# A change to a kernel

A Trainium2 kernel in Tile. Each change is traced through the code before it is run; then its result is given, and at the end why.

## The inputs

From the reference program:

~~~python
D_MODEL = 1024
BATCH = 1
SEQ = 1024
DEPTH = 1
DEC_BATCH = 1
DEC_SEQ = 64
PAST_LEN = 256
CHUNK = 64
Q_BLOCK = 128
ATTN_WIDTH = D_MODEL // 2
LRU_WIDTH = D_MODEL - ATTN_WIDTH
HEAD_DIM = 64
N_ATTN_HEADS = ATTN_WIDTH // (2 * HEAD_DIM)
V_DIM = 2 * HEAD_DIM
LRU_BLOCKS = 8
LRU_BLOCK_W = LRU_WIDTH // LRU_BLOCKS
CONV_WIDTH = 4
LRU_C = 8.0
D_FF = 2816
NUM_BUCKETS = 32
MAX_DISTANCE = 128
IN_WIDTH = 3 * ATTN_WIDTH + 2 * LRU_WIDTH
EPS = 1e-6
NEG_INF = -1e30
kernel_name = "hymba_diffattn_rglru_macaron_stream"
~~~

The reference program's inputs, by name, type and shape:

~~~text
x_prompt: float32 [1, 1024, 1024]
x_sample: float32 [1, 64, 1024]
cache_k: float32 [1, 1, 256, 4, 2, 64]
cache_v: float32 [1, 1, 256, 4, 128]
state_lru: float32 [1, 1, 512]
state_conv: float32 [1, 1, 3, 512]
rel_bias: float32 [32, 4]
norm_ffn1: float32 [1, 1024]
ffn1_gate: float32 [1, 1024, 2816]
ffn1_up: float32 [1, 1024, 2816]
ffn1_down: float32 [1, 2816, 1024]
norm_mix: float32 [1, 1024]
w_in: float32 [1, 1024, 2560]
q_norm: float32 [1, 64]
k_norm: float32 [1, 64]
lambda_q1: float32 [1, 64]
lambda_k1: float32 [1, 64]
lambda_q2: float32 [1, 64]
lambda_k2: float32 [1, 64]
subln: float32 [1, 128]
conv_w: float32 [1, 4, 512]
conv_b: float32 [1, 512]
gate_a_w: float32 [1, 8, 64, 64]
gate_a_b: float32 [1, 512]
gate_x_w: float32 [1, 8, 64, 64]
gate_x_b: float32 [1, 512]
lru_L: float32 [1, 512]
lru_out_norm: float32 [1, 512]
w_out: float32 [1, 1024, 1024]
norm_ffn2: float32 [1, 1024]
ffn2_gate: float32 [1, 1024, 2816]
ffn2_up: float32 [1, 1024, 2816]
ffn2_down: float32 [1, 2816, 1024]
~~~

## The kernel

This version passes the check below.

~~~python
from contextlib import ExitStack
import concourse.bass as bass
import concourse.tile as tile
from concourse import mybir
F32 = mybir.dt.float32
F32R = mybir.dt.float32r
I32 = mybir.dt.int32
AF = mybir.ActivationFunctionType
OP = mybir.AluOpType
PSUM = bass.MemoryType.PSUM
DRAM = bass.MemoryType.DRAM
D = 1024
NP_ = 1024
NS = 64
T = NP_ + NS
NT = 9
DFF = 2816
NF = DFF // 128
PAST = 256
KEYS = NP_ + PAST + NS
CH = [(0, 384), (384, 384), (768, 320)]
EPS = 1e-6
NBUCK = 32
LRU_POOL = True
LO_POOL = "r"
QBUF = 4
BRATE = 0.2
B0 = 12
AFILL = (7,)
LAST = (8, 0, 1, 2, 3, 4, 5, 6, 7)
RSQRT_MAGIC = float(0x5F3759DF)
def rows(t):
    return 128 if t < 8 else NS
def build(tc, I, O):
    nc = tc.nc
    V, S, PE, G, SP = nc.vector, nc.scalar, nc.tensor, nc.gpsimd, nc.sync
    class Pool:
        def __init__(self, name, bufs=1, **k):
            self.cm = tc.tile_pool(name=name, bufs=bufs, **k)
            self.p = self.cm.__enter__()
        def tile(self, shape, dt=F32, *, tag, bufs=None):
            kw = {"bufs": bufs} if bufs else {}
            return self.p.tile(shape, dt, name=tag, tag=tag, **kw)
        def close(self):
            self.cm.__exit__(None, None, None)
    def left(name, bufs=1, **k):
        return Pool(name, bufs, side="left", reuse_waits="tile", **k)
    def right(name, bufs=1, **k):
        return Pool(name, bufs, side="right", reuse_waits="tile", **k)
    const = left("const")
    st = left("st", 4)
    wraw = left("wraw", 2)
    whl = left("whl", 6)
    dram = Pool("dram", 1, space=DRAM)
    psum = {}
    def psum_main():
        psum["pg"] = Pool("pg", 6, space=PSUM, reuse_waits="tile")
        psum["pd"] = Pool("pd", 2, space=PSUM, reuse_waits="tile")
    def psum_main_close():
        psum.pop("pd").close()
        psum.pop("pg").close()
    def pg():
        return psum["pg"].tile([128, 512], tag="pg")
    def pd():
        return psum["pd"].tile([128, 512], tag="pd")
    xd = dram.tile([T, D], tag="xd")
    kd = dram.tile([4, 2, 128, KEYS], tag="kd")
    qd = dram.tile([4, 2, 128, T], tag="qd")
    vd = dram.tile([T, 512], tag="vd")
    od = dram.tile([T, 512], tag="od")
    bd = dram.tile([4, 128, 384], tag="bd")
    def bits(ap):
        return ap.bitcast(F32)
    def split(raw, hi, lo, eng=None):
        S.copy(out=hi, in_=raw)
        (eng or V).tensor_tensor(out=lo, in0=raw, in1=bits(hi), op=OP.subtract)
    order = []
    for f in range(NF):
        order += [("g1", f), ("u1", f)]
        if f % 2 == 0 and f >= 2:
            order += [("d1", f - 2), ("d1", f - 1)]
    order += [("d1", NF - 2), ("d1", NF - 1)]
    order += [("r", j) for j in range(8)]
    order += [(p, j) for p in "kqv" for j in range(4)]
    order += [("o", j) for j in (4, 5, 6, 7, 0, 1, 2, 3)]
    for f in range(NF):
        order += [("g2", f), ("u2", f)]
        if f % 2 == 0 and f >= 2:
            order += [("d2", f - 2), ("d2", f - 1)]
    order += [("d2", NF - 2), ("d2", NF - 1)]
    order.reverse()
    srcs = {
        "g1": I["g1"], "u1": I["u1"], "d1": I["d1"], "g2": I["g2"], "u2": I["u2"], "d2": I["d2"],
        "r": I["wr"], "k": I["wk"], "q": I["wq"], "v": I["wv"], "o": I["wo"],
    }
    units = {}
    def refill(n=6, eng=None):
        eng = eng or (G if order and order[-1][0] in LO_POOL else V)
        while order and len(units) < n:
            key = order.pop()
            r = wraw.tile([128, D], tag="wr")
            SP.dma_start(r, srcs[key[0]][key[1]])
            h = whl.tile([128, 2, D], F32R, tag="wh")
            split(r, h[:, 0], h[:, 1], eng)
            units[key] = h
    def newton(ms, y, t):
        V.tensor_scalar(out=y.bitcast(I32), in0=ms.bitcast(I32), scalar1=1, scalar2=None,
                        op0=OP.logical_shift_right)
        V.tensor_scalar(out=y.bitcast(I32), in0=y.bitcast(I32), scalar1=-1.0, scalar2=RSQRT_MAGIC,
                        op0=OP.mult, op1=OP.add)
        for _ in range(3):
            V.tensor_tensor(out=t, in0=y, in1=y, op=OP.mult)
            V.scalar_tensor_tensor(out=t, in0=t, scalar=-0.5, in1=ms, op0=OP.mult, op1=OP.mult)
            V.scalar_tensor_tensor(out=y, in0=t, scalar=1.5, in1=y, op0=OP.add, op1=OP.mult)
    def rstd(sums, n, w, count):
        b = 4 if w <= 8 else 1
        ms = st.tile([128, w], tag=f"ms{w}", bufs=b)
        y = st.tile([128, w], tag=f"y{w}", bufs=b)
        t = st.tile([128, w], tag=f"t{w}", bufs=b)
        V.tensor_scalar(out=ms[:n], in0=sums, scalar1=1.0 / count, scalar2=EPS, op0=OP.mult, op1=OP.add)
        newton(ms[:n], y[:n], t[:n])
        return y
    def rstd_act(sums, n, w, count):
        b = 4 if w <= 8 else 1
        ms = st.tile([128, w], tag=f"ms{w}", bufs=b)
        y = st.tile([128, w], tag=f"y{w}", bufs=b)
        t = st.tile([128, w], tag=f"t{w}", bufs=b)
        S.activation(out=y[:n], in_=sums, func=AF.Sqrt, scale=1.0 / count, bias=eps[:n])
        V.tensor_scalar(out=ms[:n], in0=sums, scalar1=1.0 / count, scalar2=EPS, op0=OP.mult, op1=OP.add)
        V.reciprocal(out=y[:n], in_=y[:n])
        V.tensor_tensor(out=t[:n], in0=y[:n], in1=y[:n], op=OP.mult)
        V.scalar_tensor_tensor(out=t[:n], in0=t[:n], scalar=-0.5, in1=ms[:n], op0=OP.mult, op1=OP.mult)
        V.scalar_tensor_tensor(out=y[:n], in0=t[:n], scalar=1.5, in1=y[:n], op0=OP.add, op1=OP.mult)
        return y
    ident = const.tile([128, 128], tag="ident")
    eps = const.tile([128, 1], tag="eps")
    V.memset(eps, EPS)
    warm = const.tile([128, 1], tag="warm")
    S.activation(out=warm, in_=eps, func=AF.Sqrt)
    def norm_pre(t, x, np_, gbc):
        n = rows(t)
        xs = np_.tile([128, D], tag="xs", bufs=2)
        s = st.tile([128, 2], tag="ssum")
        for d in range(2):
            ds = slice(d * 512, d * 512 + 512)
            sq = np_.tile([128, 512], tag="sqj", bufs=1)
            S.activation(out=sq[:n], in_=x[:n, t, ds], func=AF.Square, accum_out=s[:n, d:d + 1])
        V.tensor_tensor(out=s[:n, 0:1], in0=s[:n, 0:1], in1=s[:n, 1:2], op=OP.add)
        y = rstd_act(s[:n, 0:1], n, 1, D)
        for d in range(2):
            ds = slice(d * 512, d * 512 + 512)
            V.scalar_tensor_tensor(out=xs[:n, ds], in0=x[:n, t, ds], scalar=y[:n], in1=gbc[d][:n],
                                   op0=OP.mult, op1=OP.mult)
        return xs
    def norm_post(t, xs, xh, xl):
        n = rows(t)
        for j in range(2):
            p = pg().rearrange("p (k n) -> p k n", k=4)
            for k in range(4):
                c = 4 * j + k
                PE.transpose(out=p[:, k, :n], in_=xs[:n, c * 128:(c + 1) * 128], identity=ident[:n, :n])
            ks, ts = slice(4 * j, 4 * j + 4), slice(t * 128, t * 128 + n)
            split(p[:, :, :n], xh[:, ks, ts], xl[:, ks, ts])
    PASSES = ((0, 0), (0, 1), (1, 0))
    def proj_t(w, x2, c):
        p = pg()
        o, n = CH[c]
        w = w.rearrange("p a (k f) -> p a k f", k=8)
        for i, (k, a, b) in enumerate([(k, a, b) for k in range(8) for a, b in PASSES]):
            PE.matmul(p[:, :n], w[:, a, k, :], x2[b][:, k, o:o + n], start=i == 0, stop=i == 23)
        return p[:, :n]
    def new_xn(pool):
        return (pool.tile([128, 8, T], F32R, tag="xh"), pool.tile([128, 8, T], F32R, tag="xl"))
    def ffn(tag, x, x2, hp, sp, start, done):
        hts = {}
        def step(f, c):
            g = proj_t(units[f"g{tag}", f], x2, c)
            u = proj_t(units[f"u{tag}", f], x2, c)
            o, n = CH[c]
            if f not in hts:
                hts[f] = hp.tile([128, 2 * T], F32R, tag="h")
            h = hts[f]
            s = sp.tile([128, 384], tag="s")
            S.activation(out=s[:, :n], in_=g, func=AF.Silu)
            hf = sp.tile([128, 384], tag="hf", bufs=1)
            V.tensor_tensor(out=hf[:, :n], in0=u, in1=s[:, :n], op=OP.mult)
            S.copy(out=h[:, o:o + n], in_=hf[:, :n])
            m = min(n, NP_ - o)
            V.tensor_tensor(out=h[:, T + NS + o:T + NS + o + m], in0=hf[:, :m], in1=bits(h[:, o:o + m]),
                            op=OP.subtract)
            if m < n:
                V.tensor_tensor(out=h[:, T:T + NS], in0=hf[:, m:n], in1=bits(h[:, NP_:T]), op=OP.subtract)
            if c == 2:
                del units[f"g{tag}", f], units[f"u{tag}", f]
        def down(fs, last=False, alt=False):
            ws = [units[f"d{tag}", f] for f in fs]
            hs = [hts.pop(f) for f in fs]
            for t in LAST if last else range(NT):
                for d in range(2):
                    ds = slice(d * 512, d * 512 + 512)
                    p = pg() if alt and t % 2 else pd()
                    if t < 8:
                        seq = [(h[:, o + t * 128:o + t * 128 + 128], w[:, a, ds])
                               for h, w in zip(hs, ws) for o, a in ((0, 0), (0, 1), (T + NS, 0))]
                    else:
                        seq = [(h[:, NP_:NP_ + 128], w[:, a, ds]) for h, w in zip(hs, ws) for a in (0, 1)]
                    for i, (l, r) in enumerate(seq):
                        PE.matmul(p, l, r, start=i == 0, stop=i == len(seq) - 1)
                    V.scalar_tensor_tensor(out=x[:, t, ds], in0=p, scalar=0.5, in1=x[:, t, ds],
                                           op0=OP.mult, op1=OP.add)
                if last:
                    done(t)
            for f in fs:
                del units[f"d{tag}", f]
        start(step)
        refill()
        for f in range(2, NF):
            for c in range(3):
                step(f, c)
            refill()
            if f == NF - 2:
                down([f - 2], alt=True)
                refill()
            elif f == NF - 1:
                down([f - 2], alt=True)
                refill()
            elif f % 2 == 0:
                down([f - 2, f - 1])
                refill()
        down([NF - 2, NF - 1], True)
        refill()
    def join_halves(x):
        for d in range(2):
            ds = slice(d * 512, d * 512 + 512)
            p = pd()
            PE.matmul(p[:NS], twice, x[:, 8, ds], start=True, stop=True)
            S.copy(out=x[:NS, 8, ds], in_=p[:NS])
    def load_gain(np_, name):
        g = np_.tile([128, D], tag="gbc", bufs=1)
        SP.dma_start(g, I[name].broadcast_to([128, D]))
        return g[:, :512], g[:, 512:]
    psum_main()
    x1p = right("x1")
    x = x1p.tile([128, NT, D], tag="x")
    xnp = left("xn")
    np1 = left("np1")
    x2 = new_xn(xnp)
    def load_x(t):
        SP.dma_start(x[:rows(t), t, :], I["x"][t * 128:t * 128 + rows(t), :])
    load_x(0)
    load_x(1)
    grow = np1.tile([128, D], tag="gbc", bufs=1)[:1]
    SP.dma_start(grow, I["n1"])
    SP.dma_start(ident, I["ident"])
    load_x(2)
    sp = left("s1", 2)
    one = sp.tile([128, 384], tag="hf", bufs=1)[:1, :128]
    V.memset(one, 1.0)
    gbc = []
    for d in range(2):
        p = pd()
        PE.matmul(p, one, grow[:, d * 512:d * 512 + 512], start=True, stop=True)
        gbc.append(p)
    twice = const.tile([128, NS], tag="twice")
    cv = const.tile([128, 4, 13], tag="cv")
    qg = const.tile([128, 1], tag="qg")
    kg = const.tile([128, 64], tag="kg")
    sg = const.tile([128, 1], tag="sg")
    ones = const.tile([128, 1], tag="ones")
    nlam = const.tile([128, 1], tag="nlam")
    spc = const.tile([128, 4], tag="spc")
    def consts():
        G.memset(x[NS:128, 8, :], 0.0)
        G.tensor_tensor(out=twice, in0=ident[:, 0:NS], in1=ident[:, NS:128], op=OP.add)
        SP.dma_start(cv, I["cv"])
        SP.dma_start(qg, I["qg"])
        V.tensor_scalar(out=qg, in0=qg, scalar1=-0.125, scalar2=None, op0=OP.mult)
        SP.dma_start(kg, I["kg"].broadcast_to([128, 64]))
        SP.dma_start(sg, I["sg"])
        V.tensor_scalar(out=sg, in0=sg, scalar1=0.8, scalar2=None, op0=OP.mult)
        V.memset(ones, 1.0)
    hp = left("h1", 3)
    x2m = {"xs": {}, "ps": {}}
    def start1(step):
        xs = {}
        def pre(t):
            xs[t] = norm_pre(t, x, np1, gbc)
        def post(t):
            norm_post(t, xs.pop(t), *x2)
        pre(0)
        pre(1)
        post(0)
        pre(2)
        refill(2, G)
        for t in range(3, NT):
            load_x(t)
            if t == 4:
                refill(4, G)
        refill(6, G)
        consts()
        for t in range(1, NT):
            if t > 2:
                pre(t)
            if t > 1:
                post(t - 1)
            if t >= 3 and t % 3 == 0:
                step(0, t // 3 - 1)
            if t >= 3 and t % 3 == 2:
                step(1, t // 3 - 1)
        post(NT - 1)
        step(0, 2)
        step(1, 2)
    def done1(t):
        m = x2m
        i = LAST.index(t)
        def pre(t):
            n = rows(t)
            SP.dma_start(xd[t * 128:t * 128 + n, :], x[:n, t, :])
            m["xs"][t] = norm_pre(t, x, np1, m["gbc"])
        def post(t):
            norm_post(t, m["xs"].pop(t), *m["x2"])
        def m1(j):
            m["ps"][j] = proj_t(units["r", j], m["x2"], 0)
        if i == 0:
            m["gbc"] = load_gain(np1, "nm")
            m["x2"] = new_xn(xnp)
            return
        if i == 1:
            join_halves(x)
        if i >= 3:
            post(i - 3)
        pre(t)
        if i >= 6:
            m1(i - 6)
        if i == 8:
            post(6)
            pre(8)
            m1(3)
            post(7)
            post(8)
    ffn("1", x, x2, hp, sp, start1, done1)
    hp.close()
    sp.close()
    np1.close()
    x1p.close()
    x2 = x2m["x2"]
    tb = left("tb")
    lam = tb.tile([128, 4, 64], tag="lam")
    SP.dma_start(lam, I["lam"].broadcast_to([128, 256]).rearrange("p (a b) -> p a b", a=4))
    lp = tb.tile([128, 2, 64], tag="lp")
    V.tensor_tensor(out=lp, in0=lam[:, 0:4:2, :], in1=lam[:, 1:4:2, :], op=OP.mult)
    ls = tb.tile([128, 2], tag="ls")
    V.reduce_sum(out=ls, in_=lp, axis=mybir.AxisListType.X)
    le = tb.tile([128, 2], tag="le")
    S.activation(out=le, in_=ls, func=AF.Exp)
    V.tensor_tensor(out=nlam, in0=le[:, 1:2], in1=le[:, 0:1], op=OP.subtract)
    V.tensor_scalar(out=nlam, in0=nlam, scalar1=-0.2, scalar2=None, op0=OP.add)
    Lv = cv[:, :, 7]
    la = tb.tile([128, 4], tag="la")
    V.scalar_tensor_tensor(out=la, in0=Lv, scalar=-1.0, in1=Lv, op0=OP.mult, op1=OP.min)
    lz = tb.tile([128, 4], tag="lz")
    S.activation(out=lz, in_=la, func=AF.Exp)
    l2 = tb.tile([128, 4], tag="l2")
    V.tensor_scalar(out=l2, in0=lz, scalar1=2.0, scalar2=None, op0=OP.add)
    V.reciprocal(out=l2, in_=l2)
    lt_ = tb.tile([128, 4], tag="lt")
    V.tensor_tensor(out=lt_, in0=lz, in1=l2, op=OP.mult)
    lq = tb.tile([128, 4], tag="lq")
    V.tensor_tensor(out=lq, in0=lt_, in1=lt_, op=OP.mult)
    acc = tb.tile([128, 4], tag="acc")
    V.memset(acc, 1.0 / 17)
    for m in (15, 13, 11, 9, 7, 5, 3, 1):
        V.tensor_tensor(out=acc, in0=acc, in1=lq, op=OP.mult)
        V.tensor_scalar(out=acc, in0=acc, scalar1=1.0 / m, scalar2=None, op0=OP.add)
    V.scalar_tensor_tensor(out=acc, in0=acc, scalar=2.0, in1=lt_, op0=OP.mult, op1=OP.mult)
    V.tensor_scalar(out=la, in0=Lv, scalar1=-1.0, scalar2=0.0, op0=OP.mult, op1=OP.max)
    V.tensor_tensor(out=acc, in0=acc, in1=la, op=OP.add)
    V.tensor_scalar(out=spc, in0=acc, scalar1=8.0, scalar2=None, op0=OP.mult)
    nspc = const.tile([128, 4], tag="nspc")
    V.tensor_scalar(out=nspc, in0=acc, scalar1=-8.0, scalar2=None, op0=OP.mult)
    hot = tb.tile([NBUCK, 384], tag="hot")
    SP.dma_start(hot, I["hot"])
    rb = tb.tile([NBUCK, 4], tag="rb")
    SP.dma_start(rb, I["rel"])
    rbb = tb.tile([NBUCK, 4, 128], tag="rbb")
    V.tensor_copy(out=rbb, in_=rb.unsqueeze(2).to_broadcast([NBUCK, 4, 128]))
    for h in range(4):
        p = pd()
        PE.matmul(p[:, :384], rbb[:, h, :], hot, start=True, stop=True)
        bt = tb.tile([128, 384], tag="bt", bufs=2)
        S.copy(out=bt, in_=p[:, :384])
        SP.dma_start(bd[h], bt)
    tb.close()
    lrp = right("lr", 9)
    ltp = right("lt", 2)
    kst = right("kst")
    XW = 3 + NP_ + 3 + NS
    def slot(n, dt=F32):
        return lrp.tile([128, XW], dt, tag="L")[:, :n]
    xr = [slot(XW) for c in range(4)]
    gx = [slot(T) for c in range(4)]
    olo = {}
    for c in range(4):
        V.memset(xr[c][:, 0:3], 0.0)
        V.tensor_copy(out=xr[c][:, 3 + NP_:6 + NP_], in_=cv[:, c, 10:13])
    def evac(j, ci, p):
        c = j % 4
        o, n = CH[ci]
        m = min(n, NP_ - o)
        if j >= 4:
            S.activation(out=gx[c][:, o:o + n], in_=p, func=AF.Gelu_apprx_tanh)
            return
        S.copy(out=xr[c][:, 3 + o:3 + o + m], in_=p[:, :m])
        if m < n:
            S.copy(out=xr[c][:, 6 + NP_:XW], in_=p[:, m:n])
            SP.dma_start(O["conv"][:, c, 0, :], xr[c][:, NP_:NP_ + 3])
            SP.dma_start(O["conv"][:, c, 1, :], xr[c][:, XW - 3:XW])
    for ci in range(3):
        for j in range(4):
            evac(j, ci, x2m["ps"][j] if ci == 0 else proj_t(units["r", j], x2, ci))
            if ci == 2:
                del units["r", j]
                refill()
    for j in range(4, 8):
        for ci in range(3):
            evac(j, ci, proj_t(units["r", j], x2, ci))
        del units["r", j]
        refill()
    sb = const.tile([128, NT], tag="sb")
    V.memset(sb, 0.0)
    gates = {}
    def load_gates(c):
        gr = ltp.tile([128, 2, 128], tag="gr", bufs=1)
        G.memset(gr, 0.0)
        for b in range(2):
            bs = slice(64 * b, 64 * b + 64)
            SP.dma_start(gr[bs, 0, bs], I["ga"][2 * c + b])
            SP.dma_start(gr[bs, 1, bs], I["gi"][2 * c + b])
        gh = ltp.tile([128, 2, 128], F32R, tag="gh")
        gl = ltp.tile([128, 2, 128], F32R, tag="gl")
        split(gr, gh, gl)
        gates[c] = gh, gl
    def lru_steps():
        for c in range(4):
            gh, gl = gates.pop(c)
            if c < 3:
                load_gates(c + 1)
            seg = []
            for ci, (o, n) in enumerate(CH):
                xc = ltp.tile([128, 384], tag="xc")
                m = min(n, NP_ - o)
                for dst, src, w in ([(0, o, m)] + ([(m, 3 + NP_, n - m)] if m < n else [])):
                    V.tensor_scalar(out=xc[:, dst:dst + w], in0=xr[c][:, src:src + w], scalar1=cv[:, c, 0:1],
                                    scalar2=cv[:, c, 4:5], op0=OP.mult, op1=OP.add)
                    for j in range(1, 4):
                        V.scalar_tensor_tensor(out=xc[:, dst:dst + w], in0=xr[c][:, src + j:src + j + w],
                                               scalar=cv[:, c, j:j + 1], in1=xc[:, dst:dst + w],
                                               op0=OP.mult, op1=OP.add)
                xch = ltp.tile([128, 384], F32R, tag="xch", bufs=1)
                xcl = ltp.tile([128, 384], F32R, tag="xcl", bufs=1)
                split(xc[:, :n], xch[:, :n], xcl[:, :n])
                yield
                rig = []
                for gi in range(2):
                    p = pg()
                    for i, (w, z) in enumerate(((gh, xch), (gh, xcl), (gl, xch))):
                        PE.matmul(p[:, :n], w[:, gi, :], z[:, :n], start=i == 0, stop=i == 2)
                    gt = ltp.tile([128, 384], tag=f"gate{gi}", bufs=3)
                    S.activation(out=gt[:, :n], in_=p[:, :n], func=AF.Sigmoid, bias=cv[:, c, 5 + gi:6 + gi])
                    rig.append(gt)
                r, ig = rig
                (G if LRU_POOL else V).tensor_tensor(out=ig[:, :n], in0=ig[:, :n], in1=xc[:, :n], op=OP.mult)
                th = ltp.tile([128, 384], tag="th", bufs=3)
                S.activation(out=th[:, :n], in_=r[:, :n], func=AF.Tanh, scale=spc[:, c:c + 1])
                seg.append((r, ig, th))
                yield
            for ci, (o, n) in enumerate(CH):
                r, ig, th = seg[ci]
                S.activation(out=r[:, :n], in_=r[:, :n], func=AF.Exp, scale=nspc[:, c:c + 1])
                a2 = ltp.tile([128, 384], tag="a2", bufs=1)
                S.activation(out=a2[:, :n], in_=r[:, :n], func=AF.Square)
                V.scalar_tensor_tensor(out=th[:, :n], in0=a2[:, :n], scalar=1.0, in1=th[:, :n],
                                       op0=OP.add, op1=OP.mult)
            yield
            oh, ol = olo[c] = (slot(T, F32R), slot(T, F32R))
            prev = None
            for ci, (o, n) in enumerate(CH):
                r, ig, th = seg[ci]
                m = min(n, NP_ - o)
                S.activation(out=th[:, :n], in_=th[:, :n], func=AF.Sqrt)
                V.tensor_tensor(out=ig[:, :n], in0=ig[:, :n], in1=th[:, :n], op=OP.mult)
                hs = ltp.tile([128, 384], tag="hs")
                V.tensor_tensor_scan(out=hs[:, :m], data0=r[:, :m], data1=ig[:, :m],
                                     initial=0.0 if prev is None else prev, op0=OP.mult, op1=OP.add)
                prev = hs[:, m - 1:m]
                if m < n:
                    SP.dma_start(O["lru"][:, c, 0:1], hs[:, m - 1:m])
                    V.tensor_tensor_scan(out=hs[:, m:n], data0=r[:, m:n], data1=ig[:, m:n],
                                         initial=cv[:, c, 9:10], op0=OP.mult, op1=OP.add)
                    SP.dma_start(O["lru"][:, c, 1:2], hs[:, n - 1:n])
                (G if LRU_POOL else V).tensor_tensor(out=ig[:, :n], in0=gx[c][:, o:o + n], in1=hs[:, :n], op=OP.mult)
                S.activation(out=oh[:, o:o + n], in_=ig[:, :n], func=AF.Copy, scale=cv[:, c, 8:9])
                V.scalar_tensor_tensor(out=ol[:, o:o + n], in0=ig[:, :n], scalar=cv[:, c, 8:9],
                                       in1=bits(oh[:, o:o + n]), op0=OP.mult, op1=OP.subtract)
                sq = ltp.tile([128, 384], tag="a2", bufs=1)
                S.activation(out=sq[:, :n], in_=ig[:, :n], func=AF.Square)
                yield
                pr = pd()
                for i in range(3):
                    w = rows(3 * ci + i)
                    PE.matmul(pr[:w, i:i + 1], sq[:, i * 128:i * 128 + w], ones, start=True, stop=True)
                for w, a, b in ([(128, 0, 3)] if ci < 2 else [(128, 0, 2), (NS, 2, 3)]):
                    V.tensor_tensor(out=sb[:w, 3 * ci + a:3 * ci + b], in0=sb[:w, 3 * ci + a:3 * ci + b],
                                    in1=pr[:w, a:b], op=OP.add)
    load_gates(0)
    steps = lru_steps()
    NSTEP = 4 * 10
    def store_T(dst, col, n, hi, lo):
        SP.dma_start(dst[:, 0, :, col:col + n].rearrange("h p t -> p h t"), bits(hi[:, :, :n]))
        SP.dma_start(dst[:, 1, :, col:col + n].rearrange("h p t -> p h t"), bits(lo[:, :, :n]))
    for b in range(2):
        ckt = kst.tile([128, 4, 128], tag="kn", bufs=3)
        SP.dma_start(ckt, I["ck"][:, :, b * 128:b * 128 + 128])
        hi = kst.tile([128, 4, 128], F32R, tag="hi", bufs=1)
        lo = kst.tile([128, 4, 128], F32R, tag="lo", bufs=1)
        split(ckt, hi, lo)
        store_T(kd, NP_ + b * 128, 128, hi, lo)
    def proj_n(ps, part, half, t):
        n, ts = rows(t), slice(t * 128, t * 128 + rows(t))
        i = 0
        for j in (2 * half, 2 * half + 1):
            w = units[part, j].rearrange("p a (k f) -> p a k f", k=2)
            for kk in range(2):
                for b, a in PASSES:
                    PE.matmul(ps[:n], x2[b][:, 2 * j + kk, ts], w[:, a, kk, :],
                              start=half == 0 and i == 0, stop=half == 1 and i == 11)
                    i += 1
    g8 = "p (g d) -> p g d"
    def kq_pre(part, n, ts, p):
        sq = kst.tile([128, 512], tag="sq", bufs=1)
        S.activation(out=sq[:n], in_=p[:n], func=AF.Square)
        sm = st.tile([128, 8], tag="sm8")
        V.reduce_sum(out=sm[:n], in_=sq[:n].rearrange(g8, g=8), axis=mybir.AxisListType.X)
        y = rstd(sm[:n], n, 8, 64)
        kn = kst.tile([128, 512], tag="kn", bufs=3)
        V.tensor_tensor(out=kn[:n].rearrange(g8, g=8), in0=p[:n].rearrange(g8, g=8),
                        in1=y[:n].unsqueeze(2).to_broadcast([n, 8, 64]), op=OP.mult)
        if part == "k":
            G.tensor_tensor(out=kn[:n].rearrange(g8, g=8), in0=kn[:n].rearrange(g8, g=8),
                            in1=kg[:n].unsqueeze(1).to_broadcast([n, 8, 64]), op=OP.mult)
            SP.dma_start(O["nk"][ts, :], kn[:n])
        return kn
    def kq_post(part, t, kn):
        n = rows(t)
        pt = pd().rearrange("p (h n) -> p h n", h=4)
        for h in range(4):
            PE.transpose(out=pt[:, h, :n], in_=kn[:n, h * 128:(h + 1) * 128], identity=ident[:n, :n])
        hi = kst.tile([128, 4, 128], F32R, tag="hi", bufs=1)
        lo = kst.tile([128, 4, 128], F32R, tag="lo", bufs=1)
        if part == "k":
            split(pt[:, :, :n], hi[:, :, :n], lo[:, :, :n])
            store_T(kd, t * 128 if t < 8 else NP_ + PAST, n, hi, lo)
        else:
            S.activation(out=hi[:, :, :n], in_=pt[:, :, :n], func=AF.Copy, scale=qg)
            V.scalar_tensor_tensor(out=lo[:, :, :n], in0=pt[:, :, :n], scalar=qg, in1=bits(hi[:, :, :n]),
                                   op0=OP.mult, op1=OP.subtract)
            store_T(qd, t * 128, n, hi, lo)
    done_steps = 0
    pend = []
    count = 0
    for part in "kqv":
        for tiles in ((0, 1), (2,), (3,), (4,), (5,), (6,), (7, 8)):
            ps = {t: pg() for t in tiles}
            for half in range(2):
                for t in tiles:
                    proj_n(ps[t], part, half, t)
                    if half == 0 and pend:
                        kq_post(*pend.pop(0))
                if 8 in tiles:
                    del units[part, 2 * half], units[part, 2 * half + 1]
                    refill()
            for t in tiles:
                n, ts = rows(t), slice(t * 128, t * 128 + rows(t))
                if part == "v":
                    vt = kst.tile([128, 512], tag="kn", bufs=3)
                    S.copy(out=vt[:n], in_=ps[t][:n])
                    SP.dma_start(O["nv"][ts, :], vt[:n])
                    SP.dma_start(vd[ts, :], vt[:n])
                else:
                    pend.append((part, t, kq_pre(part, n, ts, ps[t])))
                count += 1
                want = NSTEP * count // 24
                while done_steps < want and next(steps, True) is None:
                    done_steps += 1
    for _ in steps:
        pass
    kst.close()
    ltp.close()
    xnp.close()
    psum_main_close()
    x2p = left("x2")
    x = x2p.tile([128, NT, D], tag="x")
    G.memset(x[NS:128, 8, :], 0.0)
    rB = rstd(sb, 128, NT, 512)
    ap_ = left("at")
    vp = left("vp", 2)
    qp = left("qp", QBUF)
    nbp = left("nbp")
    ktp = left("ktp", 2)
    pS = Pool("pS", 3, space=PSUM, reuse_waits="tile")
    pT = Pool("pT", 2, space=PSUM, reuse_waits="tile")
    def load_x(t):
        SP.dma_start(x[:rows(t), t, :], xd[t * 128:t * 128 + rows(t), :])
    NB = nbp.tile([128, 4, 256], tag="NB")
    mask = nbp.tile([128, 256], tag="mask")
    def load_head(h):
        kT = ktp.tile([128, 2, KEYS], F32R, tag="kT")
        v = vp.tile([128, 11, 128], tag="v")
        for b in range(2):
            G.dma_start(kT[64 * b:64 * b + 64], kd[h, b].rearrange("(c d) t -> d c t", c=2))
        hs = slice(h * 128, h * 128 + 128)
        SP.dma_start(v[:, 9:11, :], I["cvv"][:, hs].rearrange("(t p) e -> p t e", p=128))
        SP.dma_start(v[:, 0:8, :], vd[0:NP_, hs].rearrange("(t p) e -> p t e", p=128))
        last_v[0] = SP.dma_start(v[:NS, 8, :], vd[NP_:T, hs]).ins
        return kT, v
    last_q = [None]
    last_v = [None]
    def load_q(h, t):
        n = rows(t)
        q = qp.tile([128, 2, 2, 128], F32R, tag="q")
        for b in range(2):
            qi = G.dma_start(q[64 * b:64 * b + 64, :, :, :n],
                             qd[h, :, :, t * 128:t * 128 + n].rearrange("a (c d) t -> d (a c) t", c=2)
                             .rearrange("d (a c) t -> d a c t", a=2))
        last_q[0] = qi.ins
        return q
    def pieces(w):
        return [(o, max(min(512, w - o), 256)) for o in range(0, w, 512)]
    def front(h, t, q, kT, v):
        n = rows(t)
        w = (t + 1) * 128 if t < 8 else PAST + NS
        nw = min(w, 256) if t < 8 else 192
        k0 = 0 if t < 8 else NP_
        far = w - nw
        nb0 = 256 - nw if t < 8 else 0
        es = []
        sums = st.tile([128, 2], tag="sums")
        for c in range(2):
            ps = pS.tile([128, 1024], tag="S")
            for o, m in pieces(w):
                for a in range(2):
                    PE.matmul(ps[:n, o:o + m], q[:, a, c, :n], kT[:, c, k0 + o:k0 + o + m],
                              start=a == 0, stop=a == 1)
            mn = st.tile([128, 1], tag="mn")
            top = 3.0e38
            if far:
                mf = st.tile([128, 1], tag="mf")
                V.tensor_reduce(out=mf[:n], in_=ps[:n, :far], axis=mybir.AxisListType.X, op=OP.min)
                top = mf[:n]
            V.tensor_tensor_reduce(out=ps[:n, far:w], in0=ps[:n, far:w], in1=NB[:n, h, nb0:nb0 + nw], scale=1.0,
                                   scalar=top, op0=OP.add, op1=OP.min, accum_out=mn[:n])
            e = ap_.tile([128, 1024], tag="E", bufs=4)
            S.activation(out=e[:n, :w], in_=ps[:n, :w], func=AF.Exp, scale=-1.0, bias=mn[:n],
                         accum_out=sums[:n, c:c + 1])
            es.append(e)
        return dict(h=h, t=t, n=n, w=w, es=es, sums=sums, v=v)
    def middle(u):
        n, w, es, sums = u["n"], u["w"], u["es"], u["sums"]
        rc = u["rc"] = st.tile([128, 2], tag="rc")
        V.reciprocal(out=rc[:n], in_=sums[:n])
        rho = st.tile([128, 1], tag="rho")
        V.tensor_scalar(out=rho[:n], in0=rc[:n, 1:2], scalar1=sums[:n, 0:1], scalar2=nlam[:n],
                        op0=OP.mult, op1=OP.mult)
        at = es[0]
        V.scalar_tensor_tensor(out=at[:n, :w], in0=es[1][:n, :w], scalar=rho[:n], in1=at[:n, :w],
                               op0=OP.mult, op1=OP.add)
        nk = -(-w // 128)
        aT = u["aT"] = ap_.tile([128, 8, 128], tag="aT", bufs=2)
        for j in range(0, nk, 4):
            p = pT.tile([128, 4, 128], tag="T")
            m = min(4, nk - j)
            for i in range(m):
                kw = min(128, w - (j + i) * 128)
                PE.transpose(out=p[:kw, i, :n], in_=at[:n, (j + i) * 128:(j + i) * 128 + kw], identity=ident[:n, :n])
            full = m if w >= (j + m) * 128 else m - 1
            if full:
                S.copy(out=aT[:, j:j + full, :n], in_=p[:, :full, :n])
            if full < m:
                kw = w - (j + full) * 128
                S.copy(out=aT[:kw, j + full, :n], in_=p[:kw, full, :n])
    def back(u):
        n, w, v, aT, h, t = u["n"], u["w"], u["v"], u["aT"], u["h"], u["t"]
        nk = -(-w // 128)
        po = pT.tile([128, 512], tag="T")
        vi = list(range(nk)) if t < 8 else [9, 10, 8]
        for i in range(nk):
            kw = min(128, w - i * 128)
            PE.matmul(po[:n, :128], aT[:kw, i, :n], v[:kw, vi[i], :], start=i == 0, stop=i == nk - 1)
        o = ap_.tile([128, 128], tag="o", bufs=3)
        S.activation(out=o[:n], in_=po[:n, :128], func=AF.Copy, scale=u["rc"][:n, 0:1])
        SP.dma_start(od[t * 128:t * 128 + n, h * 128:h * 128 + 128], o[:n])
    def out_proj(pool, tag, w4, hi, lo, n, d):
        p = pool.tile([128, 512], tag=tag)
        ds = slice(d * 512, d * 512 + 512)
        i = 0
        for k in range(4):
            for l, a in ((hi, 0), (hi, 1), (lo, 0)):
                PE.matmul(p[:n], l(k), w4[k][:, a, ds], start=i == 0, stop=i == 11)
                i += 1
        return p, ds
    def b_half(t, d):
        w4 = [units["o", 4 + k] for k in range(4)]
        n, ts = rows(t), slice(t * 128, t * 128 + rows(t))
        p, ds = out_proj(pT, "T", w4, lambda k: olo[k][0][:, ts], lambda k: olo[k][1][:, ts], n, d)
        V.scalar_tensor_tensor(out=x[:n, t, ds], in0=p[:n], scalar=rB[:n, t:t + 1], in1=x[:n, t, ds],
                               op0=OP.mult, op1=OP.add)
    def o_tile(t, pt):
        n, ts = rows(t), slice(t * 128, t * 128 + rows(t))
        ot = op_.tile([128, 4, 128], tag="ot")
        SP.dma_start(ot[:n], od[ts, :].rearrange("p (h e) -> p h e", h=4))
        oj = op_.tile([128, 128], tag="oj", bufs=1)
        so = st.tile([128, 4], tag="so")
        for h in range(4):
            S.activation(out=oj[:n], in_=ot[:n, h, :], func=AF.Square, accum_out=so[:n, h:h + 1])
        rA = rstd(so[:n], n, 4, 128)
        G.tensor_tensor(out=ot[:n], in0=ot[:n], in1=rA[:n].unsqueeze(2).to_broadcast([n, 4, 128]), op=OP.mult)
        for h in range(4):
            PE.transpose(out=pt[:, h, :n], in_=ot[:n, h, :], identity=ident[:n, :n])
        hi = op_.tile([128, 4, 128], F32R, tag="ohi")
        lo = op_.tile([128, 4, 128], F32R, tag="olo")
        S.activation(out=hi[:, :, :n], in_=pt[:, :, :n], func=AF.Copy, scale=sg)
        V.scalar_tensor_tensor(out=lo[:, :, :n], in0=pt[:, :, :n], scalar=sg, in1=bits(hi[:, :, :n]),
                               op0=OP.mult, op1=OP.subtract)
        return hi, lo
    def a_half(t, d, hi, lo, pool, tag):
        n = rows(t)
        w4 = [units["o", k] for k in range(4)]
        p, ds = out_proj(pool, tag, w4, lambda k: hi[:, k, :n], lambda k: lo[:, k, :n], n, d)
        V.tensor_tensor(out=x[:n, t, ds], in0=p[:n], in1=x[:n, t, ds], op=OP.add)
    SP.dma_start(mask, I["mask"])
    for h in range(4):
        b = bd[h]
        SP.dma_start(NB[:, h, :], bass.AP(b.tensor, b.offset + 127, [[383, 128], [1, 256]]))
    heads = {0: load_head(0)}
    TS = [0, 1, 2, 8, 3, 4, 5, 6, 7]
    seq = [(h, t) for h in range(4) for t in TS]
    qs = [load_q(*u) for u in seq[:QBUF - 1]]
    load_x(0)
    load_x(1)
    with tc.issue_after(last_v[0]):
        for t in range(2, NT):
            load_x(t)
    fill = [(t, d) for t in range(NT) for d in range(2)]
    for _ in range(B0):
        b_half(*fill.pop(0))
    V.tensor_tensor(out=NB, in0=NB, in1=mask.unsqueeze(1).to_broadcast([128, 4, 256]), op=OP.add)
    us = []
    ots = {}
    a_done = 0
    for i, (h, t) in enumerate(seq):
        if t == TS[1] and h < 3:
            with tc.issue_after(last_q[0]):
                heads[h + 1] = load_head(h + 1)
        us.append(front(h, t, qs[i], *heads[h]))
        if i + QBUF - 1 < len(seq):
            qs.append(load_q(*seq[i + QBUF - 1]))
        if i >= 2:
            back(us[i - 2])
        if i >= 1:
            middle(us[i - 1])
        while fill and 18 - len(fill) < B0 + (i + 1) * BRATE:
            b_half(*fill.pop(0))
            if not fill:
                for k in range(4):
                    del units["o", 4 + k]
                refill()
                lrp.close()
                op_ = right("oa", 2)
        if h == 3 and t in AFILL:
            if ots:
                for d in range(2):
                    a_half(a_done, d, *ots[a_done], pT, "T")
                del ots[a_done]
                a_done += 1
            ots[a_done] = o_tile(a_done, pT.tile([128, 4, 128], tag="T"))
    back(us[-2])
    middle(us[-1])
    back(us[-1])
    pT.close()
    pS.close()
    for p in (ktp, nbp, qp, vp, ap_):
        p.close()
    psum_main()
    xnp = left("xn2")
    np2 = left("np2")
    gbc = load_gain(np2, "n2")
    x2 = new_xn(xnp)
    def opd():
        return pd().rearrange("p (h n) -> p h n", h=4)
    if not ots:
        ots[a_done] = o_tile(a_done, opd())
    xs = {}
    for t in range(NT):
        if t >= a_done:
            if t + 1 < NT:
                ots[t + 1] = o_tile(t + 1, opd())
            for d in range(2):
                a_half(t, d, *ots[t], psum["pg"], "pg")
            del ots[t]
        if t:
            norm_post(t - 1, xs.pop(t - 1), *x2)
        xs[t] = norm_pre(t, x, np2, gbc)
    for k in range(4):
        del units["o", k]
    refill()
    op_.close()
    hp = left("h2", 3)
    sp = left("s2", 2)
    def start2(step):
        step(0, 0)
        norm_post(NT - 1, xs.pop(NT - 1), *x2)
        step(1, 0)
        for c in (1, 2):
            step(0, c)
            step(1, c)
    def done2(t):
        n = rows(t)
        i = LAST.index(t)
        if i > 0:
            SP.dma_start(O["y"][t * 128:t * 128 + n, :], x[:n, t, :])
        if i == 1:
            join_halves(x)
            SP.dma_start(O["y"][NP_:T, :], x[:NS, 8, :])
    ffn("2", x, x2, hp, sp, start2, done2)
    sp.close()
    hp.close()
    np2.close()
    xnp.close()
    x2p.close()
    psum_main_close()
    dram.close()
    whl.close()
    wraw.close()
    st.close()
    const.close()
_OUTS = {
    "y": (T, D), "nk": (T, 512), "nv": (T, 512), "lru": (128, 4, 2), "conv": (128, 4, 2, 3),
}
def _bucket_onehot():
    import math
    import numpy as np
    n = NBUCK // 2
    rel = np.arange(-255, 129)
    ret = np.where(rel > 0, n, 0)
    a = np.abs(rel)
    exact = n // 2
    large = exact + (np.log(np.maximum(a, 1).astype(np.float32) / np.float32(exact))
                     / np.float32(math.log(128 / exact)) * np.float32(n - exact)).astype(np.int32)
    b = ret + np.where(a < exact, a, np.minimum(large, n - 1))
    hot = np.zeros((NBUCK, 384), np.float32)
    hot[b, np.arange(384)] = -1.0
    hot[n - 1] += 1.0
    return hot
def _layout(inp):
    import numpy as np
    c = lambda a: np.ascontiguousarray(np.asarray(a))
    i = {k: np.asarray(v) for k, v in inp.items()}
    def cols(w):
        return c(w.reshape(8, 128, -1, 128).transpose(2, 1, 0, 3).reshape(-1, 128, D))
    def kpair(w):
        return c(w.reshape(4, 2, 128, 512).transpose(0, 2, 1, 3).reshape(4, 128, D))
    def chan(v):
        return v.reshape(4, 128).T[:, :, None]
    w_in = i["w_in"][0]
    mask = np.zeros((128, 256), np.float32)
    mask[:64, 192:] = 1.0e30
    cv = np.concatenate(
        [i["conv_w"][0].T.reshape(4, 128, 4).transpose(1, 0, 2)]
        + [chan(i[k][0]) for k in ("conv_b", "gate_a_b", "gate_x_b", "lru_L", "lru_out_norm")]
        + [chan(i["state_lru"][0, 0]), i["state_conv"][0, 0].T.reshape(4, 128, 3).transpose(1, 0, 2)], axis=2)
    return {
        "x": c(np.concatenate([i["x_prompt"][0], i["x_sample"][0]], 0)),
        "g1": cols(i["ffn1_gate"][0]), "u1": cols(i["ffn1_up"][0]), "d1": c(i["ffn1_down"][0].reshape(NF, 128, D)),
        "g2": cols(i["ffn2_gate"][0]), "u2": cols(i["ffn2_up"][0]), "d2": c(i["ffn2_down"][0].reshape(NF, 128, D)),
        "wr": cols(w_in[:, 1536:]), "wq": kpair(w_in[:, :512]), "wk": kpair(w_in[:, 512:1024]),
        "wv": kpair(w_in[:, 1024:1536]), "wo": c(i["w_out"][0].reshape(8, 128, D)),
        "n1": c(i["norm_ffn1"]), "nm": c(i["norm_mix"]), "n2": c(i["norm_ffn2"]),
        "cv": c(cv),
        "qg": c(np.concatenate([i["q_norm"][0]] * 2)[:, None]), "kg": c(i["k_norm"]),
        "sg": c(i["subln"][0][:, None]),
        "lam": c(np.concatenate([i[k] for k in ("lambda_q1", "lambda_k1", "lambda_q2", "lambda_k2")], axis=1)),
        "rel": c(i["rel_bias"]),
        "ga": c(i["gate_a_w"][0]), "gi": c(i["gate_x_w"][0]),
        "ck": c(i["cache_k"][0, 0].reshape(PAST, 4, 128).transpose(2, 1, 0)),
        "cvv": c(i["cache_v"][0, 0].reshape(PAST, 512)),
        "ident": np.eye(128, dtype=np.float32), "mask": mask, "hot": _bucket_onehot(),
    }
def kernel(**inputs):
    import concourse.bacc as bacc
    from concourse.bass_utils import run_bass_kernel_spmd
    arrays = _layout(inputs)
    nc = bacc.Bacc("TRN2", target_bir_lowering=False, num_devices=1)
    ins = {k: nc.dram_tensor(f"in_{k}", a.shape, mybir.dt.from_np(a.dtype), kind="ExternalInput").ap()
           for k, a in arrays.items()}
    outs = {k: nc.dram_tensor(f"out_{k}", s, F32, kind="ExternalOutput").ap() for k, s in _OUTS.items()}
    with tile.TileContext(nc, schedule_with_timeline_sim=True) as tc:
        build(tc, ins, outs)
    r = run_bass_kernel_spmd(nc, [{f"in_{k}": a for k, a in arrays.items()}], core_ids=[0]).results[0]
    y, nk, nv = r["out_y"], r["out_nk"], r["out_nv"]
    lru, conv = r["out_lru"], r["out_conv"]
    def chan_rows(a):
        return a.transpose(1, 0).reshape(1, 1, 512)
    def conv_rows(a):
        return a.transpose(2, 1, 0).reshape(1, 1, 3, 512)
    return (
        y[:NP_].reshape(1, NP_, D), y[NP_:].reshape(1, NS, D),
        nk[:NP_].reshape(1, 1, NP_, 4, 2, 64), nv[:NP_].reshape(1, 1, NP_, 4, 128),
        chan_rows(lru[:, :, 0]), conv_rows(conv[:, :, 0]),
        nk[NP_:].reshape(1, 1, NS, 4, 2, 64), nv[NP_:].reshape(1, 1, NS, 4, 128),
        chan_rows(lru[:, :, 1]), conv_rows(conv[:, :, 1]),
    )
~~~

## The check

Each version is built for the chip and then run in the instruction-level simulator with its race detector on. The run must end, and the outputs must be finite and agree with the reference within bounds. A version can fail by a data race, a semaphore race, a deadlock, NaN or inf, wrong values, a read of memory that it has not written, or a refusal by the build. The simulator fills memory that was never written with NaN and refuses most reads of bytes that still belong to an earlier tile. Tile gives a tile its slot at its first write; tiles of one tag take their slots in the order in which the code first writes them, while other ready work may be reordered; a deadlock over slots is found when the kernel is built.

## Change 1, to the kernel above

~~~diff
--- before.py
+++ after.py
@@ -26,7 +26,7 @@
 QBUF = 4
 BRATE = 0.2
 B0 = 12
-AFILL = (7,)
+ALAG = 2
 LAST = (8, 0, 1, 2, 3, 4, 5, 6, 7)
 RSQRT_MAGIC = float(0x5F3759DF)
 def rows(t):
@@ -132,12 +132,14 @@
         V.scalar_tensor_tensor(out=t[:n], in0=t[:n], scalar=-0.5, in1=ms[:n], op0=OP.mult, op1=OP.mult)
         V.scalar_tensor_tensor(out=y[:n], in0=t[:n], scalar=1.5, in1=y[:n], op0=OP.add, op1=OP.mult)
         return y
+    NP1 = V
+    NP2 = V
     ident = const.tile([128, 128], tag="ident")
     eps = const.tile([128, 1], tag="eps")
     V.memset(eps, EPS)
     warm = const.tile([128, 1], tag="warm")
     S.activation(out=warm, in_=eps, func=AF.Sqrt)
-    def norm_pre(t, x, np_, gbc):
+    def norm_pre(t, x, np_, gbc, half=V):
         n = rows(t)
         xs = np_.tile([128, D], tag="xs", bufs=2)
         s = st.tile([128, 2], tag="ssum")
@@ -149,7 +151,7 @@
         y = rstd_act(s[:n, 0:1], n, 1, D)
         for d in range(2):
             ds = slice(d * 512, d * 512 + 512)
-            V.scalar_tensor_tensor(out=xs[:n, ds], in0=x[:n, t, ds], scalar=y[:n], in1=gbc[d][:n],
+            (half if d else V).scalar_tensor_tensor(out=xs[:n, ds], in0=x[:n, t, ds], scalar=y[:n], in1=gbc[d][:n],
                                    op0=OP.mult, op1=OP.mult)
         return xs
     def norm_post(t, xs, xh, xl):
@@ -316,7 +318,7 @@
         def pre(t):
             n = rows(t)
             SP.dma_start(xd[t * 128:t * 128 + n, :], x[:n, t, :])
-            m["xs"][t] = norm_pre(t, x, np1, m["gbc"])
+            m["xs"][t] = norm_pre(t, x, np1, m["gbc"], NP1)
         def post(t):
             norm_post(t, m["xs"].pop(t), *m["x2"])
         def m1(j):
@@ -696,6 +698,9 @@
         for i in range(nk):
             kw = min(128, w - i * 128)
             PE.matmul(po[:n, :128], aT[:kw, i, :n], v[:kw, vi[i], :], start=i == 0, stop=i == nk - 1)
+        if h == 3:
+            S.activation(out=ot[t][:n, 3, :], in_=po[:n, :128], func=AF.Copy, scale=u["rc"][:n, 0:1])
+            return
         o = ap_.tile([128, 128], tag="o", bufs=3)
         S.activation(out=o[:n], in_=po[:n, :128], func=AF.Copy, scale=u["rc"][:n, 0:1])
         SP.dma_start(od[t * 128:t * 128 + n, h * 128:h * 128 + 128], o[:n])
@@ -714,29 +719,35 @@
         p, ds = out_proj(pT, "T", w4, lambda k: olo[k][0][:, ts], lambda k: olo[k][1][:, ts], n, d)
         V.scalar_tensor_tensor(out=x[:n, t, ds], in0=p[:n], scalar=rB[:n, t:t + 1], in1=x[:n, t, ds],
                                op0=OP.mult, op1=OP.add)
-    def o_tile(t, pt):
+    def load_o(t):
         n, ts = rows(t), slice(t * 128, t * 128 + rows(t))
-        ot = op_.tile([128, 4, 128], tag="ot")
-        SP.dma_start(ot[:n], od[ts, :].rearrange("p (h e) -> p h e", h=4))
+        ot[t] = op_.tile([128, 4, 128], tag="ot", bufs=NT)
+        SP.dma_start(ot[t][:n, 0:3, :], od[ts, 0:384].rearrange("p (h e) -> p h e", h=3))
+    def o_norm(t):
+        n = rows(t)
         oj = op_.tile([128, 128], tag="oj", bufs=1)
         so = st.tile([128, 4], tag="so")
         for h in range(4):
-            S.activation(out=oj[:n], in_=ot[:n, h, :], func=AF.Square, accum_out=so[:n, h:h + 1])
+            S.activation(out=oj[:n], in_=ot[t][:n, h, :], func=AF.Square, accum_out=so[:n, h:h + 1])
         rA = rstd(so[:n], n, 4, 128)
-        G.tensor_tensor(out=ot[:n], in0=ot[:n], in1=rA[:n].unsqueeze(2).to_broadcast([n, 4, 128]), op=OP.mult)
+        G.tensor_tensor(out=ot[t][:n], in0=ot[t][:n], in1=rA[:n].unsqueeze(2).to_broadcast([n, 4, 128]), op=OP.mult)
+    def o_split(t, pt):
+        n = rows(t)
         for h in range(4):
-            PE.transpose(out=pt[:, h, :n], in_=ot[:n, h, :], identity=ident[:n, :n])
+            PE.transpose(out=pt[:, h, :n], in_=ot[t][:n, h, :], identity=ident[:n, :n])
         hi = op_.tile([128, 4, 128], F32R, tag="ohi")
         lo = op_.tile([128, 4, 128], F32R, tag="olo")
         S.activation(out=hi[:, :, :n], in_=pt[:, :, :n], func=AF.Copy, scale=sg)
         V.scalar_tensor_tensor(out=lo[:, :, :n], in0=pt[:, :, :n], scalar=sg, in1=bits(hi[:, :, :n]),
                                op0=OP.mult, op1=OP.subtract)
         return hi, lo
-    def a_half(t, d, hi, lo, pool, tag):
+    def a_tile(t, pool, tag):
         n = rows(t)
+        hi, lo = ots.pop(t)
         w4 = [units["o", k] for k in range(4)]
-        p, ds = out_proj(pool, tag, w4, lambda k: hi[:, k, :n], lambda k: lo[:, k, :n], n, d)
-        V.tensor_tensor(out=x[:n, t, ds], in0=p[:n], in1=x[:n, t, ds], op=OP.add)
+        for d in range(2):
+            p, ds = out_proj(pool, tag, w4, lambda k: hi[:, k, :n], lambda k: lo[:, k, :n], n, d)
+            V.tensor_tensor(out=x[:n, t, ds], in0=p[:n], in1=x[:n, t, ds], op=OP.add)
     SP.dma_start(mask, I["mask"])
     for h in range(4):
         b = bd[h]
@@ -755,12 +766,25 @@
         b_half(*fill.pop(0))
     V.tensor_tensor(out=NB, in0=NB, in1=mask.unsqueeze(1).to_broadcast([128, 4, 256]), op=OP.add)
     us = []
-    ots = {}
-    a_done = 0
+    ot, ots = {}, {}
+    ready = []
+    normed = split_ = a_done = 0
+    def pt4():
+        return pT.tile([128, 4, 128], tag="T")
     for i, (h, t) in enumerate(seq):
         if t == TS[1] and h < 3:
             with tc.issue_after(last_q[0]):
                 heads[h + 1] = load_head(h + 1)
+        if h == 3 and t == TS[0]:
+            while fill:
+                b_half(*fill.pop(0))
+            for k in range(4):
+                del units["o", 4 + k]
+            refill()
+            lrp.close()
+            op_ = right("oa", 2)
+            for k in TS:
+                load_o(k)
         us.append(front(h, t, qs[i], *heads[h]))
         if i + QBUF - 1 < len(seq):
             qs.append(load_q(*seq[i + QBUF - 1]))
@@ -770,19 +794,16 @@
             middle(us[i - 1])
         while fill and 18 - len(fill) < B0 + (i + 1) * BRATE:
             b_half(*fill.pop(0))
-            if not fill:
-                for k in range(4):
-                    del units["o", 4 + k]
-                refill()
-                lrp.close()
-                op_ = right("oa", 2)
-        if h == 3 and t in AFILL:
-            if ots:
-                for d in range(2):
-                    a_half(a_done, d, *ots[a_done], pT, "T")
-                del ots[a_done]
+        j = i - 27 - 2
+        if j >= 0:
+            if j >= ALAG:
+                a_tile(TS[j - ALAG], pT, "T")
                 a_done += 1
-            ots[a_done] = o_tile(a_done, pT.tile([128, 4, 128], tag="T"))
+            if j >= 1:
+                ots[TS[j - 1]] = o_split(TS[j - 1], pt4())
+                split_ += 1
+            o_norm(TS[j])
+            normed += 1
     back(us[-2])
     middle(us[-1])
     back(us[-1])
@@ -797,19 +818,19 @@
     x2 = new_xn(xnp)
     def opd():
         return pd().rearrange("p (h n) -> p h n", h=4)
-    if not ots:
-        ots[a_done] = o_tile(a_done, opd())
     xs = {}
-    for t in range(NT):
-        if t >= a_done:
-            if t + 1 < NT:
-                ots[t + 1] = o_tile(t + 1, opd())
-            for d in range(2):
-                a_half(t, d, *ots[t], psum["pg"], "pg")
-            del ots[t]
-        if t:
-            norm_post(t - 1, xs.pop(t - 1), *x2)
-        xs[t] = norm_pre(t, x, np2, gbc)
+    for j, t in enumerate(TS):
+        if normed < NT:
+            o_norm(TS[normed])
+            normed += 1
+        while split_ <= min(j + 1, NT - 1) and split_ < normed:
+            ots[TS[split_]] = o_split(TS[split_], opd())
+            split_ += 1
+        if j >= a_done:
+            a_tile(t, psum["pg"], "pg")
+        if j:
+            norm_post(TS[j - 1], xs.pop(TS[j - 1]), *x2)
+        xs[t] = norm_pre(t, x, np2, gbc, NP2)
     for k in range(4):
         del units["o", k]
     refill()
@@ -818,7 +839,7 @@
     sp = left("s2", 2)
     def start2(step):
         step(0, 0)
-        norm_post(NT - 1, xs.pop(NT - 1), *x2)
+        norm_post(TS[-1], xs.pop(TS[-1]), *x2)
         step(1, 0)
         for c in (1, 2):
             step(0, c)
~~~

### Trace

1. The diff, in order.
- `ALAG = 2` replaces `AFILL`. `NP1`, `NP2` are `V`, and `norm_pre` gains `half`, which picks the engine of its second half.
- `back`: head 3 writes `ot[t][:n, 3, :]` from `po` and skips the store to `od`.
- `o_tile` becomes `load_o` (tag `ot`, `bufs=NT`, DMA from `od[ts, 0:384]`), `o_norm` and `o_split`. `a_half` becomes `a_tile`.
- At `h == 3 and t == TS[0]`: fill drained, o4..o7 deleted, `lrp` closed, `op_` opened, nine `load_o` calls.
- A per-unit pipeline over `j = i - 29`, using `pT` tag `T`.
- The tail loop runs over `TS`, and `start2` posts `TS[-1]`.

2. `norm_pre`. `(half if d else V)` with `NP1 = NP2 = V` and default `V` always gives the vector engine, so its instructions are unchanged.

3. Fill and the moved block. `fill` has 18 entries, and 12 go before the loop. The loop condition `18 - len(fill) < 12 + (i + 1) * 0.2` pops at about i = 0, 5, 10, 15, 20, 25, so `fill` is empty by i = 27. The inner `while fill` does nothing, and the closures read `units["o", 4 + k]` before they are deleted. After deletion `units` holds o0 and o1, and `refill()` adds o2, o3, g2 0, u2 0: six in six `whl` slots. `a_tile` finds o0..o3. This closes.

4. Space. `op_` was 2·2048 + 512 + 4·2048 = 12800 bytes. It is now 9·2048 + 512 + 8192 = 27136.
   The tightest point with `op_` open is the tail: `wraw` 8192, `whl` 49152, `x2` 36864, `xn2` 2·34816 = 69632, `np2` 4096 + 8192 + 2048 = 14336. Together these are 178176.
   `const` at 32-byte padding is 512+32+32+256+224+32+256+160+64 = 1568. `st` is 17 tags·4·32 + 3·64 = 2368. With `op_` the total is 209248.
   The Trainium skill's SBUF page leaves about 208 KiB, 212992 bytes. The unchanged first FFN needs 178176 + `s1` 4608 + `h1` 26112 + 3936 = 212832, so that figure is usable, and 209248 fits.
   In attention, left is 57344 + 36864 + 72192 + 3936 = 170336, plus 27136 on the right. That fits as well.

5. Head-3 write in `back`. The scalar engine reads `po` in PSUM and writes fp32 SBUF, which is legal. `ot[t]` exists for every t from i = 27, and the first head-3 `back` is at i = 29. The columns written, index 3, are disjoint from `0:3`. The nine tiles have nine slots, so none is reused.

6. `load_o` reads. The line is `SP.dma_start(ot[t][:n, 0:3, :], od[ts, 0:384]...)`. Who writes `od[ts, 0:384]` before it? The store in `back`, for h = 0, 1, 2. The loop calls `back(us[i - 2])` after `front`, and the new block sits before `front`.
   - i = 26: `back(us[24])`, where seq[24] = (2, TS[6]) = (2, 5).
   - i = 27: the block runs first and calls `load_o(k)` for all of `TS`, 6 and 7 included. Only later in the same trip comes `back(us[25])`, where seq[25] = (2, TS[7]) = (2, 6).
   - i = 28: `back(us[26])`, where seq[26] = (2, 7).
   So when `load_o(6)` and `load_o(7)` are traced, `od[768:1024, 256:384]` has no earlier writer.

7. Does anything else fill those bytes? `od` is a DRAM tile with `bufs=1`, and the only store to it is the one in `back`. Columns 0:256 of those rows come from heads 0 and 1, long before. Columns 256:384 come only from head 2, and `ot[6][:, 2, :]` and `ot[7][:, 2, :]` have no second load. Could the scheduler place the store first? Dependencies follow traced order: the later store is a write after the read and waits for it. The loads therefore read never-written DRAM on every legal schedule, which the simulator holds as NaN.

8. Consequence. `o_norm(6)` would square `ot[6][:n, 2, :]`, `rstd` and the multiply would carry NaN on, and `a_tile` would put it into `x` rows 768 to 1023. The bad read itself comes first, at the DMA.

9. Remaining pipeline. At i = 29, j = 0, `back(us[27])` has completed `ot[0]`, then `o_norm(0)`. At i = 32, j = 3: `a_tile(TS[1])`, `o_split(TS[2])`, `o_norm(TS[3])`. At i = 35, j = 6: `a_tile(TS[4])`, `o_split(TS[5])`, `o_norm(TS[6])`. Counters end at `a_done` 5, `split_` 6, `normed` 7. Each `ots` entry is popped before the next split, so `ohi` and `olo` hold two at most. PSUM is 3·2 + 2 = 8 banks as before, and each `T` tile is read before its second successor.

10. Tail. j = 0 and 1 norm TS[7] and TS[8], whose head-3 parts come from the last two `back` calls. At j = 5 the guard 6 <= 6 splits TS[6] and `a_tile(TS[5])` runs. j = 6 and 7 split TS[7] and TS[8], and j = 8 runs the last `a_tile`. `xs` holds two at most. `start2` leaves tile 7 for after `step(0, 0)`, which reads only columns 0 to 383, from tiles 0, 1, 2. This closes.

11. Weighing. Space, slots, counters and engines hold. The certain fault is step 6: two loads of `od` traced ahead of their head-2 stores. The forecast is a failure on a read of never-written memory. NaN is the other face of the same fault, should the simulator let the DMA copy the fill pattern.

Verdict before the run: it reads memory that it has not written, or goes out of bounds (chance of passing: 4 in 100).

### Result

The version produced NaN or inf.

~~~text
NonfiniteError: od_73 has 16384 nan elements, 33.33333333333333%
~~~

## Trying a fix

Step 6 of the trace found this fault: two loads are traced before their head-2 stores. The message's `16384` is 128 * 128, one missing head-2 block, and `33.33333333333333%` is one of the three heads in a 128 by 384 `load_o` read of `od`, the tile printed as `od_73`.

~~~diff
--- before.py
+++ after.py
@@ -784,5 +784,5 @@
             lrp.close()
             op_ = right("oa", 2)
-            for k in TS:
+            for k in TS[:7]:
                 load_o(k)
         us.append(front(h, t, qs[i], *heads[h]))
@@ -791,4 +791,6 @@
         if i >= 2:
             back(us[i - 2])
+            if h == 3 and us[i - 2]["h"] == 2:
+                load_o(us[i - 2]["t"])
         if i >= 1:
             middle(us[i - 1])
~~~

At i = 27 and 28 the loads of tiles 6 and 7 now follow `back(us[25])` and `back(us[26])`, so all nine reads have stores before them. Their head-3 writes come at i = 34 and after the loop. The order stays `TS`, with nine slots and no new space. The remaining risk is a later race or value fault in the new pipeline that the NaN hid; its counters and two-deep splits close. Chance of passing: 90 in 100.

The patched version passed the check.

The pass bears out the trace order as the fault, and the patch cures it (not run on a chip). Only the loads of tiles 6 and 7 move, behind the stores they read, and the other seven stay batched. The two hunks were tested only together. The forecast's "head-3 writes come at i = 34 and after the loop" is false: both come after the loop, in `back(us[-2])` and `back(us[-1])`.

## Why change 1 failed

The rule comes from the code: a load gets only what stores traced before it have written, so each read of `od` has to be traced after the last `back` that fills the rows and columns it reads. Before the change `o_tile` was first called at i = 35, long after the head-2 stores.

A chip would be harmed too (not run): by the code, the later stores can only follow the loads, so tiles 6 and 7 would take stale DRAM bytes as head 2's output.

The trace in hindsight. Step 6 decided it, with step 7 excluding any other writer or a second load. The recounts agree: seq[25] = (2, 6), seq[26] = (2, 7), 27136 bytes for `op_`, and counters ending at 5, 6 and 7. Step 9's pop of each `ots` entry before the next split holds only inside the loop: in the tail, at j = 5, TS[6] is split before `a_tile(TS[5])` pops its pair, and the two entries fit the two slots. The message settles the doubt left in step 11 and agrees with step 8: NaN was reported in the load's source, so the fault showed before the `x` rows of step 8. The patched version's pass agrees with the closings on space, slots and the tail loop in the simulator, and no second fault showed.

To carry over. When a change hoists or batches loads of a DRAM scratch tile in a software-pipelined loop, write down the trip in which each stored slice is traced, lag included, and compare, for each load, the trip and the place within it with those of the stores to the slices that this load reads.
